# Routing pipeline of the expert loop deepened by one item: slot one-hots, row indices and gates made two items ahead

A Trainium2 kernel in raw Bass, reviewed for correctness before it was run.

## The reference

~~~python
import jax, jax.numpy as jnp
from jax import lax
import numpy as np
D_MODEL = 1024
BATCH = 1
SEQ = 512
DEPTH = 1
HEAD_DIM = 64
A_Q_HEADS = 8
A_KV_HEADS = 2
B_Q_HEADS = 8
B_KV_HEADS = 2
A_Q = A_Q_HEADS * HEAD_DIM
A_KV = A_KV_HEADS * HEAD_DIM
B_Q = B_Q_HEADS * HEAD_DIM
B_KV = B_KV_HEADS * HEAD_DIM
IN_COLS = A_Q + 2 * A_KV + B_Q + 2 * B_KV + 2 * D_MODEL
Q_BLOCK = 128
WINDOW = 128
GRID_W = 64
ROPE_THETA = 10000.0
N_EXPERTS = 32
TOP_K = 4
D_FF = 1024
SWIGLU_LIMIT = 7.0
SWIGLU_ALPHA = 1.702
MOE_BLOCK = 128
EPS = 1e-6
NEG_INF = -1e30
kernel_name = "hybrid_gated_gqa_window_sink_moe_encoder"
def rmsnorm(x, g):
    xf = x.astype(jnp.float32)
    y = xf * lax.rsqrt(jnp.mean(xf * xf, axis=-1, keepdims=True) + EPS)
    return (y * g.astype(jnp.float32)).astype(x.dtype)
def rope_rotate(x, cos, sin):
    half = x.shape[-1] // 2
    xf = x.astype(jnp.float32)
    x1, x2 = xf[..., :half], xf[..., half:]
    c = cos[:, None, :]
    s = sin[:, None, :]
    return jnp.concatenate([x1 * c - x2 * s, x2 * c + x1 * s], axis=-1).astype(x.dtype)
def rope_1d_tables(seq):
    pos = jnp.arange(seq, dtype=jnp.float32)
    inv = ROPE_THETA ** (-jnp.arange(0, HEAD_DIM, 2, dtype=jnp.float32) / HEAD_DIM)
    ang = pos[:, None] * inv[None, :]
    return jnp.cos(ang), jnp.sin(ang)
def rope_axial_tables(seq):
    rows = seq // GRID_W
    row = jnp.broadcast_to(jnp.arange(rows, dtype=jnp.float32)[:, None], (rows, GRID_W)).reshape(-1)
    col = jnp.broadcast_to(jnp.arange(GRID_W, dtype=jnp.float32)[None, :], (rows, GRID_W)).reshape(-1)
    axis_dim = HEAD_DIM // 2
    inv = ROPE_THETA ** (-jnp.arange(0, axis_dim, 2, dtype=jnp.float32) / axis_dim)
    ang = jnp.concatenate([row[:, None] * inv[None, :], col[:, None] * inv[None, :]], axis=-1)
    return jnp.cos(ang), jnp.sin(ang)
def global_axial_gqa(q, k, v, q_gain, k_gain, cos, sin):
    bsz, seq = q.shape[0], q.shape[1]
    q = rope_rotate(rmsnorm(q, q_gain), cos, sin)
    k = rope_rotate(rmsnorm(k, k_gain), cos, sin)
    groups = A_Q_HEADS // A_KV_HEADS
    nb = seq // Q_BLOCK
    scale = HEAD_DIM ** -0.5
    qb = q.reshape(bsz, nb, Q_BLOCK, A_KV_HEADS, groups, HEAD_DIM).transpose(1, 0, 2, 3, 4, 5)
    def one_block(qblk):
        s = jnp.einsum('bqkgd,bskd->bkgqs', qblk, k, preferred_element_type=jnp.float32) * scale
        p = jax.nn.softmax(s, axis=-1).astype(v.dtype)
        return jnp.einsum('bkgqs,bskd->bqkgd', p, v)
    o = lax.map(one_block, qb)
    return o.transpose(1, 0, 2, 3, 4, 5).reshape(bsz, seq, A_Q)
def window_sink_gqa(q, k, v, sink, cos, sin):
    bsz, seq = q.shape[0], q.shape[1]
    q = rope_rotate(q, cos, sin)
    k = rope_rotate(k, cos, sin)
    groups = B_Q_HEADS // B_KV_HEADS
    nb = seq // Q_BLOCK
    span = Q_BLOCK + 2 * WINDOW
    scale = HEAD_DIM ** -0.5
    qb = q.reshape(bsz, nb, Q_BLOCK, B_KV_HEADS, groups, HEAD_DIM)
    pad = ((0, 0), (WINDOW, WINDOW), (0, 0), (0, 0))
    kpad = jnp.pad(k, pad)
    vpad = jnp.pad(v, pad)
    kidx = jnp.arange(nb)[:, None] * Q_BLOCK + jnp.arange(span)[None, :]
    kwin = kpad[:, kidx]
    vwin = vpad[:, kidx]
    n = jnp.arange(nb)[:, None, None]
    qpos = n * Q_BLOCK + jnp.arange(Q_BLOCK)[None, :, None]
    kpos = n * Q_BLOCK - WINDOW + jnp.arange(span)[None, None, :]
    mask = (jnp.abs(kpos - qpos) <= WINDOW) & (kpos >= 0) & (kpos < seq)
    s = jnp.einsum('bnqkgd,bnjkd->bnkgqj', qb, kwin, preferred_element_type=jnp.float32) * scale
    s = jnp.where(mask[None, :, None, None], s, NEG_INF)
    sink_logit = jnp.broadcast_to(
        sink.astype(jnp.float32).reshape(1, 1, B_KV_HEADS, groups, 1, 1), s.shape[:-1] + (1,))
    p = jax.nn.softmax(jnp.concatenate([s, sink_logit], axis=-1), axis=-1)[..., :-1]
    o = jnp.einsum('bnkgqj,bnjkd->bnqkgd', p.astype(v.dtype), vwin)
    return o.reshape(bsz, seq, B_Q)
def clamped_swiglu(gu):
    gate, up = gu[..., :D_FF], gu[..., D_FF:]
    gate = jnp.minimum(gate, SWIGLU_LIMIT)
    up = jnp.clip(up, -SWIGLU_LIMIT, SWIGLU_LIMIT)
    return (up + 1.0) * (gate * jax.nn.sigmoid(SWIGLU_ALPHA * gate))
def moe(h, w_router, b_router, w_gate_up, b_gate_up, w_down, b_down):
    bsz, seq, d = h.shape
    T = bsz * seq
    hf = h.reshape(T, d)
    logits = jnp.einsum('td,de->te', hf, w_router, preferred_element_type=jnp.float32) \
        + b_router.astype(jnp.float32)
    top_vals, top_idx = lax.top_k(logits, TOP_K)
    gate = jax.nn.softmax(top_vals, axis=-1)
    A = T * TOP_K
    e_flat = top_idx.reshape(A)
    tok_flat = jnp.arange(A, dtype=jnp.int32) // TOP_K
    g_flat = gate.reshape(A)
    order = jnp.argsort(e_flat, stable=True)
    e_sorted = e_flat[order]
    counts = jnp.bincount(e_flat, length=N_EXPERTS)
    padded = (counts + MOE_BLOCK - 1) // MOE_BLOCK * MOE_BLOCK
    ends_p = jnp.cumsum(padded)
    starts_p = ends_p - padded
    starts = jnp.cumsum(counts) - counts
    rank = jnp.arange(A, dtype=jnp.int32) - starts[e_sorted]
    dest = starts_p[e_sorted] + rank
    n_blocks = -(-A // MOE_BLOCK) + N_EXPERTS
    R = n_blocks * MOE_BLOCK
    row_tok = jnp.full((R,), T, jnp.int32).at[dest].set(tok_flat[order])
    row_gate = jnp.zeros((R,), jnp.float32).at[dest].set(g_flat[order])
    block_exp = jnp.minimum(
        jnp.searchsorted(ends_p, jnp.arange(n_blocks) * MOE_BLOCK, side='right'), N_EXPERTS - 1)
    h_pad = jnp.concatenate([hf, jnp.zeros((1, d), hf.dtype)], axis=0)
    xs = h_pad[row_tok].reshape(n_blocks, MOE_BLOCK, d)
    def run_block(args):
        xb, e = args
        gu = xb @ w_gate_up[e] + b_gate_up[e]
        return clamped_swiglu(gu) @ w_down[e] + b_down[e]
    ys = lax.map(run_block, (xs, block_exp)).reshape(R, d)
    ys = ys.astype(jnp.float32) * row_gate[:, None]
    out = jax.ops.segment_sum(ys, row_tok, num_segments=T + 1)[:T]
    return out.astype(h.dtype).reshape(bsz, seq, d)
def setup_inputs(seed: int = 0) -> dict:
    key = jax.random.key(seed)
    ks = jax.random.split(key, 20)
    f32 = jnp.float32
    nrm = lambda k, shape: jax.random.normal(k, shape, dtype=f32)
    L, D, E, F = DEPTH, D_MODEL, N_EXPERTS, D_FF
    return {
        "x": nrm(ks[0], (BATCH, SEQ, D)),
        "g_mix": 1.0 + 0.02 * nrm(ks[1], (L, D)),
        "w_in": nrm(ks[2], (L, D, IN_COLS)) * D ** -0.5,
        "qa_norm": 1.0 + 0.02 * nrm(ks[3], (L, HEAD_DIM)),
        "ka_norm": 1.0 + 0.02 * nrm(ks[4], (L, HEAD_DIM)),
        "sink_b": 0.5 * nrm(ks[5], (L, B_Q_HEADS)),
        "w_branch_a": nrm(ks[6], (L, A_Q, D)) * A_Q ** -0.5,
        "w_branch_b": nrm(ks[7], (L, B_Q, D)) * B_Q ** -0.5,
        "w_out": nrm(ks[8], (L, D, D)) * D ** -0.5,
        "g_ffn": 1.0 + 0.02 * nrm(ks[9], (L, D)),
        "w_router": nrm(ks[10], (L, D, E)) * D ** -0.5,
        "b_router": 0.01 * nrm(ks[11], (L, E)),
        "w_gate_up": nrm(ks[12], (L, E, D, 2 * F)) * D ** -0.5,
        "b_gate_up": 0.01 * nrm(ks[13], (L, E, 2 * F)),
        "w_down": nrm(ks[14], (L, E, F, D)) * F ** -0.5,
        "b_down": 0.01 * nrm(ks[15], (L, E, D)),
        "g_final": 1.0 + 0.02 * nrm(ks[16], (D,)),
    }
def reference(x, g_mix, w_in, qa_norm, ka_norm, sink_b, w_branch_a, w_branch_b, w_out,
              g_ffn, w_router, b_router, w_gate_up, b_gate_up, w_down, b_down, g_final):
    bsz, seq, _ = x.shape
    cos_ax, sin_ax = rope_axial_tables(seq)
    cos_1d, sin_1d = rope_1d_tables(seq)
    splits = np.cumsum([A_Q, A_KV, A_KV, B_Q, B_KV, B_KV, D_MODEL]).tolist()
    for l in range(DEPTH):
        h = rmsnorm(x, g_mix[l])
        proj = h @ w_in[l]
        qa, ka, va, qb, kb, vb, gate_a, gate_b = jnp.split(proj, splits, axis=-1)
        qa = qa.reshape(bsz, seq, A_Q_HEADS, HEAD_DIM)
        ka = ka.reshape(bsz, seq, A_KV_HEADS, HEAD_DIM)
        va = va.reshape(bsz, seq, A_KV_HEADS, HEAD_DIM)
        qb = qb.reshape(bsz, seq, B_Q_HEADS, HEAD_DIM)
        kb = kb.reshape(bsz, seq, B_KV_HEADS, HEAD_DIM)
        vb = vb.reshape(bsz, seq, B_KV_HEADS, HEAD_DIM)
        oa = global_axial_gqa(qa, ka, va, qa_norm[l], ka_norm[l], cos_ax, sin_ax)
        ob = window_sink_gqa(qb, kb, vb, sink_b[l], cos_1d, sin_1d)
        merged = jax.nn.sigmoid(gate_a) * (oa @ w_branch_a[l]) \
            + jax.nn.sigmoid(gate_b) * (ob @ w_branch_b[l])
        x = x + merged @ w_out[l]
        h2 = rmsnorm(x, g_ffn[l])
        x = x + moe(h2, w_router[l], b_router[l], w_gate_up[l], b_gate_up[l], w_down[l], b_down[l])
    return rmsnorm(x, g_final)
_drawn_inputs = setup_inputs
def setup_inputs(seed=0):
    import zlib
    import numpy as np
    out = dict(_drawn_inputs(seed))
    spreads = {}
    factors = {'g_mix': 3.598,
     'qa_norm': 6.707,
     'ka_norm': 8.0,
     'sink_b': 64.0,
     'b_gate_up': 28.463,
     'b_down': 33.095,
     'g_final': 8.153,
     'g_ffn': 3.299,
     'b_router': 4.682}
    for name, (base, spread) in spreads.items():
        noise = np.random.default_rng([zlib.crc32(name.encode()), seed]).standard_normal(out[name].shape)
        drawn = base * np.exp(spread * noise) if base else spread * noise
        out[name] = __import__('jax').numpy.asarray(drawn.astype(out[name].dtype))
    for name, factor in factors.items():
        out[name] = (out[name] * factor).astype(out[name].dtype)
    return out
~~~

## The kernel before

This version passed the check below.

Parts that the change does not touch are left out, as marked.

~~~python
import numpy as np
import concourse.bass as bass
from concourse import mybir
from contextlib import ExitStack
SEQ, D, HD = 512, 1024, 64
NT, KD = SEQ // 128, D // 128
E, FF, TOPK = 32, 1024, 4
CAP = 96
PASSES = -(-SEQ // CAP)
EPS = 1e-6
SLOT = 2048
NRAW = 8
NSPLIT = 6
NIN, NIN_SPLIT = 4, 3
NCH = 12
def encoder_block(nc, x, g_mix, w_in, qa_norm, ka_norm, sink_b, w_branch_a, w_branch_b, w_out, g_ffn, w_router,
                  b_router, w_gate_up, b_gate_up, w_down, b_down, g_final, rope, h2buf, acc, bias_parts, out):
    F32, BF16, I32, F32R = mybir.dt.float32, mybir.dt.bfloat16, mybir.dt.int32, mybir.dt.float32r
    ALU, ACT, AX = mybir.AluOpType, mybir.ActivationFunctionType, mybir.AxisListType
    NEG = -1e30
    ROWS = SEQ + CAP
    JOBS = 16
    SCALE = HD ** -0.5
    ctx = ExitStack()
    with ctx:
        def sb(name, shape, dt=F32):
            return ctx.enter_context(nc.sbuf_tensor(name, shape, dt))
        def sem(name):
            return ctx.enter_context(nc.semaphore(name))
        ARENA = (nc.sbuf_usable_end - 196 * 1024) // 32 * 32
# ... lines 31 to 59 left out
        WO_RAW, WO_HI = (16, 24, 188, 32), (80, 88, 112, 40)
# ... lines 61 to 75 left out
        XT = at("XT", 178, [128, 2, KD, CAP], F32R)
# ... lines 77 to 89 left out
        iota_cap = sb("iota_cap", [128, CAP])
        part_mod = sb("part_mod", [128, CAP])
        erow = sb("erow", [128, E])
        passoff = sb("passoff", [128, 8])
        idle_row = sb("idle_row", [128, 1])
        idle_neg = sb("idle_neg", [128, 1])
        feats = sb("feats", [128, NT, E, 6], BF16)
        shared = sb("shared", [128, 512])
        rp = shared[:, :].rearrange("p (c t n) -> p c t n", t=4, n=32)
        posx = shared[:, 0:128].rearrange("p (c e) -> p c e", e=E)
        ex = shared[:, 128:256].rearrange("p (c e) -> p c e", e=E)
        onehot = shared[:, 256:448].bitcast(BF16).rearrange("p (c n) -> p c n", n=CAP)
        gains = sb("gains", [128, 2, HD])
        sink = sb("sink", [128, 8])
        brt = sb("brt", [128, E])
        gcol = sb("gcol", [128, KD])
        eps = sb("eps", [128, 1])
        warm = sb("warm", [128, 1])
        ss = sb("ss", [128, NT])
        rstd = sb("rstd", [128, NT])
        hs = sb("hs", [128, NT, 12])
        mx = sb("mx", [128, 4])
        negm = sb("negm", [128, 2, 4])
        esink = sb("esink", [128, 2, 4])
        psum_p = sb("psum_p", [128, 2, 4])
        rinv = sb("rinv", [128, 4])
        lg = sb("lg", [128, NT, E])
        m8 = sb("m8", [128, 8])
        m8x = sb("m8x", [128, 8])
        repl = sb("repl", [128, E])
        mask = sb("mask", [128, NT, E], BF16)
        negl = sb("negl", [128, NT])
        gsum = sb("gsum", [128, NT])
        cmax = sb("cmax", [128, 1])
        over = sb("over", [128, 8])
        npass = sb("npass", [128, 1])
        items_i = sb("items_i", [128, 2], I32)
        tgt = sb("tgt", [128, NT])
        sel = sb("sel", [96, CAP], BF16)
        f6 = sb("f6", [CAP, 6])
        s1 = sb("s1", [CAP, 1])
        s2 = sb("s2", [CAP, 1])
        idx = sb("idx", [CAP, 4], I32)
        gate_c = sb("gate_c", [CAP, 1])
        assert nc.sbuf_base <= ARENA
        ps = ctx.enter_context(nc.psum_tensor("ps", [128, 8, 512], F32))
        idx_ps = ps[0:CAP, 7, 448:454]
        ADDED = 3 * 16
        x_in = [sem(f"x_in{c}") for c in range(NT)]
        g_mix_in = sem("g_mix_in")
        consts_in = sem("consts_in")
        late_in = sem("late_in")
        chunk_in = [sem(f"chunk_in{s}") for s in range(NIN)]
        wo_in = [sem(f"wo_in{s}") for s in range(4)]
        expert_in = [sem(f"expert_in{s}") for s in range(NCH)]
        in_hi = sem("in_hi")
        in_lo = sem("in_lo")
        in_used = sem("in_used")
        branches_used = sem("branches_used")
        ex_hi = sem("ex_hi")
        ex_lo = sem("ex_lo")
        ex_used = sem("ex_used")
        pool_step = sem("pool_step")
        eps_set = sem("eps_set")
        ident_set = sem("ident_set")
        pool_past = sem("pool_past")
        zero_set = sem("zero_set")
        pool_consts = sem("pool_consts")
        part_mod_set = sem("part_mod_set")
        gcol_ps = sem("gcol_ps")
        gcol_ready = sem("gcol_ready")
        sq_done = sem("sq_done")
        rt_done = sem("rt_done")
        dve_step = sem("dve_step")
        xn_ready = sem("xn_ready")
        hT_ps = sem("hT_ps")
        hT_hi = sem("hT_hi")
        hT_lo = sem("hT_lo")
        proj_ps = sem("proj_ps")
        proj_out = sem("proj_out")
        hs_ready = sem("hs_ready")
        hrt_done = sem("hrt_done")
        rope_done = sem("rope_done")
        qT_ps = sem("qT_ps")
        qT_a = sem("qT_a")
        qT_d = sem("qT_d")
        scores_ps = sem("scores_ps")
# ... lines 177 to 213 left out
        bias_back = sem("bias_back")
        onehot_ready = sem("onehot_ready")
        idx_done = sem("idx_done")
        idx_ready = sem("idx_ready")
        gathered = sem("gathered")
        scattered = sem("scattered")
        xt_ps = sem("xt_ps")
        xt_hi = sem("xt_hi")
        xt_lo = sem("xt_lo")
        sel_ready = sem("sel_ready")
        gate_ready = sem("gate_ready")
        pair_ps = sem("pair_ps")
        clamp_ready = sem("clamp_ready")
# ... lines 227 to 229 left out
        hidT_hi = sem("hidT_hi")
        hidT_lo = sem("hidT_lo")
        down_begun = sem("down_begun")
        y_ready = sem("y_ready")
# ... lines 234 to 241 left out
        IN_CHUNKS, CHUNKS = 14, 18
# ... lines 243 to 252 left out
        def raw_slot(i, s):
            n = (i * NCH + s + NRAW - 2) % NRAW
            return raw[:, n, :] if isinstance(n, int) else raw[:, bass.ds(n, 1), :].rearrange("p one n -> p (one n)")
        def load_expert(sp, i, s, e):
            dst = raw_slot(i, s)
# ... lines 258 to 264 left out
        WW = 384
        block = ctx.enter_context(nc.Block())
        @block.sync
        def _(sp):
# ... lines 269 to 291 left out
            sp.wait_ge(wout_ps, 2 * NT)
            sp.wait_ge(scattered, ADDED)
            sp.dma_start(bias_tab[0:96, :], bias_parts).then_inc(bias_back, 16)
            for s in range(4, NRAW):
# ... lines 296 to 301 left out
            with sp.Fori(1, items) as i:
                for s in range(NCH):
                    sp.wait_ge(ex_lo, i * NCH + s - NRAW + 1)
                    load_expert(sp, i, s, i % E)
            sp.wait_ge(scattered, items * 16 + ADDED)
            acc_v = acc[0:SEQ, :].rearrange("(c p) n -> c p n", p=128)
            out_v = out.rearrange("b (c p) n -> (b c) p n", p=128)
# ... lines 309 to 315 left out
        def _(pool):
# ... lines 317 to 329 left out
            g.memset(part_mod[:, :], 999.0)
            g.memset(feats[:, :, :, 2:3], 1.0).then_inc(pool_step, 1)
            pool.wait_ge(pool_step, 2)
            g.affine_select(out=identb[:, :], in_=identb[:, :], compare_op=ALU.not_equal, fill=1.0, base=0,
# ... lines 334 to 347 left out
            g.iota(idle_neg[:, :], pattern=[[0, 1]], base=-SEQ, channel_multiplier=-1,
                   allow_small_or_imprecise_dtypes=True)
            g.iota(feats[:, :, :, 0:1], pattern=[[0, NT], [0, E], [0, 1]], base=0, channel_multiplier=1,
                   allow_small_or_imprecise_dtypes=True)
            g.iota(feats[:, :, :, 1:2], pattern=[[128, NT], [0, E], [0, 1]], base=0, channel_multiplier=0,
                   allow_small_or_imprecise_dtypes=True).then_inc(pool_consts, 1)
            pool.wait_ge(pool_consts, 1)
# ... lines 355 to 358 left out
            pool.wait_ge(zero_set, 1)
            pool.dma_start(h2buf[SEQ:ROWS, :], zeros[:, :]).then_inc(scattered, 16)
            pool.dma_start(acc[SEQ:ROWS, :], zeros[:, :]).then_inc(scattered, 16)
            for q in range(3):
                rows = slice(32 * q, 32 * q + 32)
                pool.dma_start(bias32[rows, 0:2 * FF], b_gate_up[0]).then_inc(bias_in, 16)
                pool.dma_start(bias32[rows, 2 * FF:3 * FF], b_down[0]).then_inc(bias_in, 16)
            pool.wait_ge(bias_in, 96)
            chain = [2]
            def link(ins):
                chain[0] += 1
                ins.then_inc(pool_step, 1)
                pool.wait_ge(pool_step, chain[0])
            part1, part2 = slice(32, 64), slice(64, 96)
            link(g.tensor_copy(bias_new[0:96, :], bias32[0:96, :]))
            for rows in (part1, part2):
# ... lines 375 to 378 left out
            pool.wait_ge(bias_ready, 1)
            pool.dma_start(bias_parts, bias_new[0:96, :]).then_inc(scattered, 16)
            pool.wait_ge(rows_stored, 2 * NT * 16)
            pool.wait_ge(scattered, ADDED)
            def gather(col):
                g.indirect_dma_start(out=xg, out_offset=None, in_=h2buf,
                                     in_offset=bass.IndirectOffsetOnAxis(ap=idx[:, col:col + 1], axis=0)
                                     ).then_inc(gathered, 16)
            pool.wait_ge(idx_ready, 1)
            gather(0)
            pool.wait_ge(items_ready, 1)
            items = pool.value_load(items_i[0:1, 0:1], min_val=E, max_val=E * PASSES)
            with pool.Fori(0, items, 4) as i4:
                for u in range(4):
                    pool.wait_ge(idx_ready, i4 + u + 2)
                    pool.wait_ge(xt_ps, i4 + u + 1)
                    pool.sem_inc(pool_past, 1)
                    gather((u + 1) % 4)
                    pool.wait_ge(scattered, 16 * (i4 + u) + ADDED)
                    pool.wait_ge(y_ready, 2 * (i4 + u) + 3)
                    pool.sem_inc(pool_past, 1)
                    g.indirect_dma_start(out=acc, out_offset=bass.IndirectOffsetOnAxis(ap=idx[:, u:u + 1], axis=0),
                                         in_=ysb, in_offset=None, compute_op=ALU.add).then_inc(scattered, 16)
        @block.scalar
        def _(act):
# ... lines 404 to 454 left out
            for grp in range(7):
                if grp == 3:
                    act.wait_ge(scattered, ADDED)
                if grp:
                    in_split_hi(2 * grp + 2)
# ... lines 460 to 590 left out
            def act_item(i, nxt):
# ... lines 592 to 611 left out
                act.wait_ge(ex_used, (i + 1) * NCH + NSPLIT)
                act.wait_ge(gate_ready, i + 1)
                act.wait_ge(scattered, 16 * i + ADDED)
                for t in range(2):
                    a.activation(ysb[:, t * 512:(t + 1) * 512], ps[0:CAP, 4 + t, :], ACT.Copy,
                                 scale=gate_c[:, 0:1]).then_inc(y_ready, 1)
            with act.Fori(0, last_item) as i:
                act_item(i, True)
# ... lines 620 to 629 left out
        def _(dve):
            v = nc.vector
            steps = [0]
            def link(ins):
                steps[0] += 1
                ins.then_inc(dve_step, 1)
                dve.wait_ge(dve_step, steps[0])
            for c in range(NT):
                dve.wait_ge(rt_done, c + 1)
# ... lines 639 to 661 left out
            for c in range(NT):
# ... lines 663 to 667 left out
                link(v.tensor_tensor(rt1, qk[:, c, 0:768], qk[:, c, 0:768], ALU.mult))
                v.tensor_reduce(hs[:, c, :], rt1.rearrange("p (h n) -> p h n", n=HD), AX.X,
                                ALU.add).then_inc(hs_ready, 1)
                dve.wait_ge(hrt_done, c + 1)
                link(v.reciprocal(hs[:, c, :], hs[:, c, :]))
# ... lines 673 to 678 left out
                for br in range(2):
# ... lines 680 to 689 left out
                    v.tensor_tensor(x1, x1, t2, ALU.subtract)
                    last = v.tensor_tensor(x2, x2, t1, ALU.add)
                last.then_inc(rope_done, 1)
                in_split_lo(2 * c + 9)
# ... lines 694 to 698 left out
            def row_max(j):
                w = SEQ if j < 8 else WW
                dve.wait_ge(scores_ps, j + 1)
                if j:
                    dve.wait_ge(negm_ready, j)
                link(v.reduce_max(mx[:, :], ps[:, 0:4, 0:w], AX.X))
                if j < 8:
                    v.tensor_scalar(negm[:, j % 2, :], mx[:, :], -SCALE, None, ALU.mult).then_inc(negm_ready, 1)
# ... lines 707 to 709 left out
            def diagonals(j):
                dve.wait_ge(exps_done, 4 * j + 4)
                total = psum_p[:, j % 2, :]
                if j >= 8:
                    dve.wait_ge(esink_done, j - 7)
                    link(v.tensor_tensor(total, total, esink[:, j % 2, :], ALU.add))
                if j:
                    dve.wait_ge(diag_ready, j)
# ... lines 718 to 766 left out
            for c in range(KD):
# ... lines 768 to 772 left out
                link(v.tensor_tensor(mtmp[:, c % 2, :], gT[:, 8 + c, :], ps[:, b + 1, :], ALU.mult))
                v.tensor_tensor(mT[:, c, :], mT[:, c, :], mtmp[:, c % 2, :], ALU.add).then_inc(merged, 1)
                merge_lo(c)
                if c in (4, 5):
# ... lines 777 to 779 left out
            def residual(n):
                c, t = n // 2, n % 2
                dve.wait_ge(wout_ps, n + 1)
                half = xs[:, c, t * 512:(t + 1) * 512]
                v.tensor_tensor(half, half, ps[:, 4 + n % 4, :], ALU.add).then_inc(x1_ready, 1)
            def norm(c):
                dve.wait_ge(rt2_done, c + 1)
# ... lines 787 to 797 left out
            def choose(c):
                dve.wait_ge(logits_ps, c + 1)
                link(v.tensor_tensor(lg[:, c, :], ps[:, 2 + c % 2, c * E:(c + 1) * E], brt[:, :], ALU.add))
                if c:
                    dve.wait_ge(mask_ready, c)
# ... lines 803 to 808 left out
            def softmax(c0, c1):
# ... lines 810 to 812 left out
                link(v.tensor_tensor(exs, exs, mask[:, c0:c1, :], ALU.mult))
                link(v.tensor_reduce(total, exs, AX.X, ALU.add))
                link(v.reciprocal(total, total))
                link(v.tensor_tensor(exs, exs, total.unsqueeze(2).to_broadcast([128, c1 - c0, E]), ALU.mult))
                for part in range(3, 6):
                    link(v.tensor_copy(feats[:, c0:c1, :, part], exs))
                    if part < 5:
                        link(v.tensor_tensor(exs, exs, feats[:, c0:c1, :, part], ALU.subtract))
            def ex_split_lo(i, s):
                dve.wait_ge(ex_hi, i * NCH + s + 1)
                v.tensor_tensor(split[:, s % NSPLIT, 1, :], raw_slot(i, s), split[:, s % NSPLIT, 0, :].bitcast(F32),
                                ALU.subtract).then_inc(ex_lo, 1)
            link(v.memset(m8x[:, :], 3e38))
            for n in range(4):
                residual(n)
            norm(0)
            norm(1)
            residual(4)
            residual(5)
            h2_out(0)
            norm(2)
            residual(6)
            choose(0)
            h2_out(1)
            ex_split_lo(0, 0)
            residual(7)
            h2_out(2)
            norm(3)
            choose(1)
            choose(2)
            h2_out(3)
            softmax(0, 3)
            choose(3)
            dve.wait_ge(pos_ps, 1)
            link(v.scalar_tensor_tensor(out=posx[:, :, :], in0=ps[:, 4, 0:128].rearrange("p (c e) -> p c e", e=E),
                                        scalar=1024.0, in1=mask[:, :, :], op0=ALU.add, op1=ALU.mult))
            v.tensor_scalar(posx[:, :, :], posx[:, :, :], -1024.0, None, ALU.add).then_inc(route_ready, 1)
            softmax(3, 4)
            dve.wait_ge(route_ready, 1)
            first = steps[0]
            def serve(i, n_link):
                e, b = i % E, i // E
                v.tensor_scalar(tgt[:, :], posx[:, :, bass.ds(e, 1)].rearrange("p c one -> p (c one)"),
                                passoff[:, bass.ds(b, 1)], None, ALU.subtract).then_inc(dve_step, 1)
                dve.wait_ge(dve_step, n_link)
                v.tensor_tensor(onehot, iota_cap[:, :].unsqueeze(1).to_broadcast([128, NT, CAP]),
                                tgt[:, :].unsqueeze(2).to_broadcast([128, NT, CAP]),
                                ALU.is_equal).then_inc(onehot_ready, 1)
            def index(n, n_link, col):
                dve.wait_ge(idx_done, n)
                v.tensor_copy(f6[:, :], idx_ps).then_inc(dve_step, 1)
                dve.wait_ge(dve_step, n_link)
                v.tensor_reduce(s1[:, :], f6[:, 0:2], AX.X, ALU.add)
                v.tensor_tensor(s2[:, :], f6[:, 2:3], idle_neg[0:CAP, :], ALU.mult).then_inc(dve_step, 1)
                dve.wait_ge(dve_step, n_link + 1)
                v.scalar_tensor_tensor(out=idx[:, col], in0=s2[:, :], scalar=idle_row[0:CAP, 0:1], in1=s1[:, :],
                                       op0=ALU.add, op1=ALU.add).then_inc(idx_ready, 1)
            def rows_lo(n):
                dve.wait_ge(xt_hi, n)
                for t in range(2):
                    last = v.tensor_tensor(XT[:, 1, 4 * t:4 * t + 4, :],
                                           ps[:, t, 0:4 * CAP].rearrange("p (k n) -> p k n", n=CAP),
                                           XT[:, 0, 4 * t:4 * t + 4, :].bitcast(F32), ALU.subtract)
                last.then_inc(xt_lo, 1)
            def hidden_lo(half, n):
                dve.wait_ge(hidT_hi, n)
                v.tensor_tensor(hidT[:, 1, 4 * half:4 * half + 4, :],
                                ps[:, 6 + half, 0:4 * CAP].rearrange("p (k n) -> p k n", n=CAP),
                                hidT[:, 0, 4 * half:4 * half + 4, :].bitcast(F32),
                                ALU.subtract).then_inc(hidT_lo, 1)
            serve(0, first + 1)
            index(1, first + 2, slice(0, 1))
            steps[0] = first + 3
            link(v.reduce_max(cmax[:, :], ps[:, 4, 128:160], AX.X))
            link(v.tensor_scalar(over[:, 0:PASSES - 1], passoff[:, 1:PASSES], cmax[:, 0:1], None, ALU.is_lt))
            link(v.tensor_reduce(npass[:, :], over[:, 0:PASSES - 1], AX.X, ALU.add))
            link(v.tensor_scalar(npass[:, :], npass[:, :], 1.0, float(E), ALU.add, ALU.mult))
            v.tensor_scalar(items_i[:, 1:2], npass[:, :], -1.0, None, ALU.add)
            v.tensor_copy(items_i[:, 0:1], npass[:, :]).then_inc(items_ready, 1)
            dve.wait_ge(items_ready, 1)
            last_item = dve.value_load(items_i[0:1, 1:2], min_val=E - 1, max_val=E * PASSES - 1)
            base = steps[0] - 3
            for s in range(1, 5):
                ex_split_lo(0, s)
            rows_lo(1)
            ex_split_lo(0, 5)
            PER = 7
            dve.sem_inc(hid_ready, 1)
            dve.sem_inc(hidT_lo, 1)
            def dve_item(i, nxt):
                at = i * PER + base + 3
                dve.wait_ge(idx_done, i + 1)
                serve(i + 1, at + 1)
                e = i % E
                dve.wait_ge(down_begun, i + 1)
                v.tensor_scalar(sel[:, :], part_mod[0:96, :], erow[0:96, bass.ds(e, 1)], None,
                                ALU.is_equal).then_inc(sel_ready, 1)
                ex_split_lo(i, 6)
                dve.wait_ge(y_ready, 2 * i + 1)
                dve.wait_ge(idx_ready, i + 1)
                v.tensor_reduce(gate_c[:, :], f6[:, 3:6], AX.X, ALU.add).then_inc(gate_ready, 1)
                ex_split_lo(i, 7)
                dve.wait_ge(gate_ready, i + 1)
                dve.wait_ge(scattered, 16 * i + ADDED - 32)
                index(i + 2, at + 2, bass.ds((i + 1) % 4, 1))
                ex_split_lo(i, 8)
                for half in range(2):
                    b = 2 * half
                    dve.wait_ge(pair_ps, 2 * i + half + 1)
                    dve.wait_ge(hid_ready, 2 * i + half + 1)
                    v.tensor_scalar(gc, ps[0:CAP, b, :], 7.0, None, ALU.min).then_inc(clamp_ready, 1)
                    v.tensor_scalar(uc, ps[0:CAP, b + 1, :], 7.0, -7.0, ALU.min, ALU.max).then_inc(dve_step, 1)
                    dve.wait_ge(dve_step, at + (4 if half == 0 else 6))
                    dve.wait_ge(clamp_ready, 2 * i + half + 1)
                    v.scalar_tensor_tensor(out=uc, in0=uc, scalar=1.0, in1=gc, op0=ALU.add,
                                           op1=ALU.mult).then_inc(dve_step, 1)
                    dve.wait_ge(dve_step, at + (5 if half == 0 else 7))
                    dve.wait_ge(sig_done, 2 * i + half + 1)
                    if half == 0:
                        dve.wait_ge(hidT_ps, 2 * i + 1)
                    v.tensor_tensor(hid[:, half * 512:(half + 1) * 512], uc, sg, ALU.mult).then_inc(hid_ready, 1)
                    if half == 0:
                        ex_split_lo(i, 9)
                        ex_split_lo(i, 10)
                        hidden_lo(0, 2 * i + 1)
                        ex_split_lo(i, 11)
                if nxt:
                    ex_split_lo(i + 1, 0)
                hidden_lo(1, 2 * i + 2)
                if nxt:
                    ex_split_lo(i + 1, 1)
                rows_lo(i + 2)
                if nxt:
                    for s in (2, 3, 4, 5):
                        ex_split_lo(i + 1, s)
            with dve.Fori(0, last_item) as i:
                dve_item(i, True)
            dve_item(last_item, False)
            dve.wait_ge(gfin_in, 16)
            links_done = last_item * PER + PER + base + 3
            for c in range(NT):
                dve.wait_ge(frt_done, c + 1)
                v.reciprocal(rstd[:, c:c + 1], ss[:, c:c + 1]).then_inc(dve_step, 1)
                dve.wait_ge(dve_step, links_done + c + 1)
                v.scalar_tensor_tensor(out=fin[:, c, :], in0=fin[:, c, :], scalar=rstd[:, c:c + 1], in1=gfin,
                                       op0=ALU.mult, op1=ALU.mult).then_inc(out_ready, 1)
        @block.tensor
        def _(pe):
            t_ = nc.tensor
            mm = t_.matmul
            def mm_split(dst, lhsT, rhs, start, stop):
                mm(dst, lhsT(0), rhs(0), start=start, stop=False)
                mm(dst, lhsT(0), rhs(1), start=False, stop=False)
                return mm(dst, lhsT(1), rhs(0), start=False, stop=stop)
            pe.wait_ge(ident_set, 1)
            pe.wait_ge(g_mix_in, 16)
# ... lines 969 to 1003 left out
            for n in range(12):
# ... lines 1005 to 1009 left out
                for u in range(4):
                    col = (4 * t + u) * 128
                    last = t_.transpose(ps[:, 4 + t, u * 128:(u + 1) * 128], qk[:, c, col:col + 128], ident[:, :])
                last.then_inc(qT_ps, 1)
            pe.wait_ge(qT_a, 6)
# ... lines 1015 to 1017 left out
            def scores(j):
                br, h = j // 8, j % 8
                if j:
                    pe.wait_ge(exps_done, 4 * j)
                r = slice(64 * (h % 2), 64 * (h % 2) + 64)
                q, k = qT[r, 6 * br + h // 2, :], qT[r, 6 * br + 4 + h // 4, :]
                for n in range(NT):
                    qn = q[:, n * 128:(n + 1) * 128]
                    if br == 0:
                        last = mm(ps[:, n, :], qn, k, start=True, stop=True)
                        continue
                    w = window(n)
                    c0 = (w[0] - n + 1) * 128
                    mm(ps[:, n, c0:c0 + 128 * len(w)], qn, k[:, w[0] * 128:(w[-1] + 1) * 128], start=True, stop=False)
                    mm(ps[:, n, 0:128], identb[:, :], (mask_lo if n else mask_all)[:, :], start=False, stop=False)
                    last = mm(ps[:, n, 256:384], identb[:, :], (mask_hi if n < NT - 1 else mask_all)[:, :],
                              start=False, stop=True)
                last.then_inc(scores_ps, 1)
            def values(j):
                br, h = j // 8, j % 8
                pe.wait_ge(diag_ready, j + 1)
                for kb in range(NT):
# ... lines 1040 to 1047 left out
                    for n in (range(NT) if br == 0 else window(kb)):
                        c0 = kb * 128 if br == 0 else (kb - n + 1) * 128
                        last = mm(ps[:, 4 + m % 3, n * 128:(n + 1) * 128], probs[:, j % 2, n, c0:c0 + 128],
                                  diag[:, n, :], start=True, stop=True)
                    last.then_inc(pT_ps, 1)
# ... lines 1053 to 1056 left out
                if br == 0:
                    for kb in range(NT):
                        if kb < 2:
                            pe.wait_ge(pT_a, 2 * j + kb + 1)
                        else:
                            pe.wait_ge(pT_d, 2 * j + kb - 1)
                        last = mm(o, v_sb[:, kb, vc:vc + 64], pT[:, kb, :], start=(kb == 0), stop=(kb == NT - 1))
                else:
                    pe.wait_ge(pT_a, 2 * j + 2)
                    for n in range(NT):
                        pe.wait_ge(pT_d, 2 * j + (1 if n < 2 else 2))
                        w = window(n)
                        for kb in w:
                            last = mm(o[:, n * 128:(n + 1) * 128], v_sb[:, kb, vc:vc + 64],
                                      pT[:, kb, n * 128:(n + 1) * 128], start=(kb == w[0]), stop=(kb == w[-1]))
                last.then_inc(pv_ps, 1)
# ... lines 1073 to 1114 left out
                    pe.wait_ge(h2T_a, c)
                    pe.wait_ge(h2T_d, c)
                for k in range(KD):
                    last = t_.transpose(ps[:, k // 4, (k % 4) * 128:(k % 4 + 1) * 128],
                                        xn2[c][:, k * 128:(k + 1) * 128], ident[:, :])
                last.then_inc(h2T_ps, 1)
            def router(c):
                pe.wait_ge(h2T_a, c + 1)
                pe.wait_ge(h2T_d, c + 1)
                if c >= 2:
                    pe.wait_ge(lg_ready, c - 1)
                for k in range(KD):
                    last = mm(ps[:, 2 + c % 2, c * E:(c + 1) * E], h2T[:, c % 2, k, :], wr[:, k, :],
                              start=(k == 0), stop=(k == KD - 1))
                last.then_inc(logits_ps, 1)
            for j in range(4):
                pe.wait_ge(wo_lo_done, j + 1)
                for n in range(4):
                    out_part(n, j)
            out_half(4)
            out_half(5)
            h2_transpose(0)
            out_half(6)
            router(0)
            h2_transpose(1)
            out_half(7)
            pe.wait_ge(wout_ps, 2 * NT)
            pe.sem_inc(ex_used, NSPLIT - 1)
            h2_transpose(2)
            router(1)
            router(2)
            h2_transpose(3)
            router(3)
            for c in range(NT):
                pe.wait_ge(mask_ready, c + 1)
                for d in range(c + 1):
                    mm(ps[:, 4, c * E:(c + 1) * E], (tri if d == c else onesb)[:, :], mask[:, d, :],
                       start=(d == 0), stop=(d == c))
            for d in range(NT):
                last = mm(ps[:, 4, 128:128 + E], onesb[:, :], mask[:, d, :], start=(d == 0), stop=(d == NT - 1))
            last.then_inc(pos_ps, 1)
            def slots(i, n):
                pe.wait_ge(onehot_ready, n)
                pe.wait_ge(hidT_lo, 2 * i - 1)
                for c in range(NT):
                    last = mm(idx_ps, onehot[:, c, :],
                              feats[:, c, bass.ds(i % E, 1), :].rearrange("p one f -> p (one f)"),
                              start=(c == 0), stop=(c == NT - 1))
                last.then_inc(idx_done, 1)
            def rows_in(n):
                pe.wait_ge(gathered, n * 16)
                for k in range(KD):
                    last = t_.transpose(ps[:, k // 4, (k % 4) * CAP:(k % 4 + 1) * CAP],
                                        xg[:, (k // 2) * 256 + k % 2:(k // 2 + 1) * 256:2], ident[0:CAP, 0:CAP])
                last.then_inc(xt_ps, 1)
            pe.wait_ge(onehot_ready, 1)
            for c in range(NT):
                last = mm(idx_ps, onehot[:, c, :], feats[:, c, 0, :], start=(c == 0), stop=(c == NT - 1))
            last.then_inc(idx_done, 1)
            pe.wait_ge(items_ready, 1)
            items = pe.value_load(items_i[0:1, 0:1], min_val=E, max_val=E * PASSES)
            rows_in(1)
            pe.wait_ge(bias_back, 16)
            pe.sem_inc(down_begun, 1)
            pe.sem_inc(hidT_ps, 1)
            with pe.Fori(0, items) as i:
                def hidden_T(half):
                    pe.wait_ge(hid_ready, 2 * i + half + 2)
                    if half:
                        pe.wait_ge(idx_ready, i + 2)
                    for k in range(4):
                        last = t_.transpose(ps[:, 6 + half, k * CAP:(k + 1) * CAP],
                                            hid[:, half * 512 + (k // 2) * 256 + k % 2:
                                                half * 512 + (k // 2 + 1) * 256:2],
                                            ident[0:CAP, 0:CAP])
                    last.then_inc(hidT_ps, 1)
                pe.wait_ge(xt_lo, i + 1)
                for half in range(2):
                    b = 2 * half
                    if half:
                        pe.wait_ge(hid_ready, 2 * i + 1)
                    for s in range(4 * half, 4 * half + 4):
                        pe.wait_ge(ex_lo, i * NCH + s + 1)
                        for k in range(2):
                            for t in range(2):
                                last = mm_split(ps[0:CAP, b + t, :], lambda p: XT[:, p, 2 * (s % 4) + k, :],
                                                lambda p: expert_w(s, p, k, t),
                                                start=(s % 4 == 0 and k == 0), stop=False)
                        last.then_inc(ex_used, 1)
                        if s == 2:
                            slots(i + 1, i + 2)
                        if s == 6:
                            hidden_T(0)
                    pe.wait_ge(sel_ready, i + 1)
                    for t in range(2):
                        col = t * FF + half * 512
                        last = mm(ps[0:CAP, b + t, :], sel[:, :], bias_tab[0:96, col:col + 512], start=False, stop=True)
                    last.then_inc(pair_ps, 1)
                pe.wait_ge(y_ready, 2 * i + 1)
                for t in range(2):
                    col = 2 * FF + t * 512
                    last = mm(ps[0:CAP, 4 + t, :], sel[:, :], bias_tab[0:96, col:col + 512], start=True, stop=False)
                last.then_inc(down_begun, 1)
                for half in range(2):
                    if half:
                        hidden_T(1)
                        rows_in(i + 2)
                    pe.wait_ge(hidT_lo, 2 * i + half + 2)
                    for s in range(8 + 2 * half, 10 + 2 * half):
                        pe.wait_ge(ex_lo, i * NCH + s + 1)
                        for k in range(2):
                            for t in range(2):
                                last = mm_split(ps[0:CAP, 4 + t, :], lambda p: hidT[:, p, 2 * (s - 8) + k, :],
                                                lambda p: expert_w(s, p, k, t),
                                                start=False, stop=(s == 11 and k == 1))
                        last.then_inc(ex_used, 1)
_INS = ['x', 'g_mix', 'w_in', 'qa_norm', 'ka_norm', 'sink_b', 'w_branch_a', 'w_branch_b', 'w_out', 'g_ffn', 'w_router',
        'b_router', 'w_gate_up', 'b_gate_up', 'w_down', 'b_down', 'g_final']
def rope_tables():
    grid = 64
    t = np.arange(SEQ)
    inv_ax = np.float32(10000.0) ** (-np.arange(0, HD // 2, 2, dtype=np.float32) / np.float32(HD // 2))
    inv_1d = np.float32(10000.0) ** (-np.arange(0, HD, 2, dtype=np.float32) / np.float32(HD))
    row, col = (t // grid).astype(np.float32), (t % grid).astype(np.float32)
    ax = np.concatenate([row[:, None] * inv_ax, col[:, None] * inv_ax], axis=-1).astype(np.float32)
    d1 = (t.astype(np.float32)[:, None] * inv_1d).astype(np.float32)
    return np.stack([np.cos(ax), np.sin(ax), np.cos(d1), np.sin(d1)], axis=1).astype(np.float32)
def kernel(**inputs):
    import concourse.bacc as _bacc
    from concourse.bass_utils import run_bass_kernel_spmd as _run
    nc = _bacc.Bacc("TRN2", target_bir_lowering=False, num_devices=1)
    f32 = mybir.dt.float32
    arrays, args = {}, []
    for name in _INS:
        a = np.ascontiguousarray(inputs[name])
        arrays[f"in_{name}"] = a
        args.append(nc.dram_tensor(f"in_{name}", a.shape, mybir.dt.from_np(a.dtype), kind="ExternalInput").ap())
    tables = rope_tables()
    arrays["rope_tables"] = tables
    args.append(nc.dram_tensor("rope_tables", tables.shape, f32, kind="ExternalInput").ap())
    args.append(nc.dram_tensor("h2_rows", (SEQ + CAP, D), f32, kind="Internal").ap())
    args.append(nc.dram_tensor("sum_rows", (SEQ + CAP, D), f32, kind="Internal").ap())
    args.append(nc.dram_tensor("bias_parts", (E * 3, 3 * D), mybir.dt.bfloat16, kind="Internal").ap())
    args.append(nc.dram_tensor("out", (1, SEQ, D), f32, kind="ExternalOutput").ap())
# ... lines 1259 to 1262 left out
~~~

## The change

The change makes the row indices for an expert item one item earlier, so that the gather of the next item's rows no longer waits for an index computed in the same trip. A second one-hot and index round runs before the loop, and each trip then serves item `i + 2` instead of `i + 1`. Because `f6` no longer belongs to the current item when its gate is needed, the gate is reduced inside `index` into a four-column ring `gates`, beside the `idx` ring. Each trip then copies its own column into `gate_c`.

~~~diff
--- before.py
+++ after.py
@@ -129,8 +129,9 @@
         f6 = sb("f6", [CAP, 6])
         s1 = sb("s1", [CAP, 1])
         s2 = sb("s2", [CAP, 1])
         idx = sb("idx", [CAP, 4], I32)
+        gates = sb("gates", [CAP, 4])
         gate_c = sb("gate_c", [CAP, 1])
         assert nc.sbuf_base <= ARENA
         ps = ctx.enter_context(nc.psum_tensor("ps", [128, 8, 512], F32))
         idx_ps = ps[0:CAP, 7, 448:454]
@@ -862,8 +863,9 @@
                 dve.wait_ge(idx_done, n)
                 v.tensor_copy(f6[:, :], idx_ps).then_inc(dve_step, 1)
                 dve.wait_ge(dve_step, n_link)
                 v.tensor_reduce(s1[:, :], f6[:, 0:2], AX.X, ALU.add)
+                v.tensor_reduce(gates[:, col], f6[:, 3:6], AX.X, ALU.add)
                 v.tensor_tensor(s2[:, :], f6[:, 2:3], idle_neg[0:CAP, :], ALU.mult).then_inc(dve_step, 1)
                 dve.wait_ge(dve_step, n_link + 1)
                 v.scalar_tensor_tensor(out=idx[:, col], in0=s2[:, :], scalar=idle_row[0:CAP, 0:1], in1=s1[:, :],
                                        op0=ALU.add, op1=ALU.add).then_inc(idx_ready, 1)
@@ -881,9 +883,12 @@
                                 hidT[:, 0, 4 * half:4 * half + 4, :].bitcast(F32),
                                 ALU.subtract).then_inc(hidT_lo, 1)
             serve(0, first + 1)
             index(1, first + 2, slice(0, 1))
-            steps[0] = first + 3
+            serve(1, first + 4)
+            dve.wait_ge(idx_ready, 1)
+            index(2, first + 5, slice(1, 2))
+            steps[0] = first + 6
             link(v.reduce_max(cmax[:, :], ps[:, 4, 128:160], AX.X))
             link(v.tensor_scalar(over[:, 0:PASSES - 1], passoff[:, 1:PASSES], cmax[:, 0:1], None, ALU.is_lt))
             link(v.tensor_reduce(npass[:, :], over[:, 0:PASSES - 1], AX.X, ALU.add))
             link(v.tensor_scalar(npass[:, :], npass[:, :], 1.0, float(E), ALU.add, ALU.mult))
@@ -900,22 +905,22 @@
             dve.sem_inc(hid_ready, 1)
             dve.sem_inc(hidT_lo, 1)
             def dve_item(i, nxt):
                 at = i * PER + base + 3
-                dve.wait_ge(idx_done, i + 1)
-                serve(i + 1, at + 1)
+                dve.wait_ge(idx_done, i + 2)
+                serve(i + 2, at + 1)
                 e = i % E
                 dve.wait_ge(down_begun, i + 1)
                 v.tensor_scalar(sel[:, :], part_mod[0:96, :], erow[0:96, bass.ds(e, 1)], None,
                                 ALU.is_equal).then_inc(sel_ready, 1)
                 ex_split_lo(i, 6)
                 dve.wait_ge(y_ready, 2 * i + 1)
-                dve.wait_ge(idx_ready, i + 1)
-                v.tensor_reduce(gate_c[:, :], f6[:, 3:6], AX.X, ALU.add).then_inc(gate_ready, 1)
+                v.tensor_copy(gate_c[:, :], gates[:, bass.ds(i % 4, 1)]).then_inc(gate_ready, 1)
                 ex_split_lo(i, 7)
                 dve.wait_ge(gate_ready, i + 1)
-                dve.wait_ge(scattered, 16 * i + ADDED - 32)
-                index(i + 2, at + 2, bass.ds((i + 1) % 4, 1))
+                dve.wait_ge(idx_ready, i + 2)
+                dve.wait_ge(scattered, 16 * i + ADDED - 16)
+                index(i + 3, at + 2, bass.ds((i + 2) % 4, 1))
                 ex_split_lo(i, 8)
                 for half in range(2):
                     b = 2 * half
                     dve.wait_ge(pair_ps, 2 * i + half + 1)
@@ -1154,9 +1159,9 @@
                 last = mm(ps[:, 4, 128:128 + E], onesb[:, :], mask[:, d, :], start=(d == 0), stop=(d == NT - 1))
             last.then_inc(pos_ps, 1)
             def slots(i, n):
                 pe.wait_ge(onehot_ready, n)
-                pe.wait_ge(hidT_lo, 2 * i - 1)
+                pe.wait_ge(hidT_lo, 2 * i - 3)
                 for c in range(NT):
                     last = mm(idx_ps, onehot[:, c, :],
                               feats[:, c, bass.ds(i % E, 1), :].rearrange("p one f -> p (one f)"),
                               start=(c == 0), stop=(c == NT - 1))
@@ -1170,8 +1175,13 @@
             pe.wait_ge(onehot_ready, 1)
             for c in range(NT):
                 last = mm(idx_ps, onehot[:, c, :], feats[:, c, 0, :], start=(c == 0), stop=(c == NT - 1))
             last.then_inc(idx_done, 1)
+            pe.wait_ge(onehot_ready, 2)
+            pe.wait_ge(idx_ready, 1)
+            for c in range(NT):
+                last = mm(idx_ps, onehot[:, c, :], feats[:, c, 1, :], start=(c == 0), stop=(c == NT - 1))
+            last.then_inc(idx_done, 1)
             pe.wait_ge(items_ready, 1)
             items = pe.value_load(items_i[0:1, 0:1], min_val=E, max_val=E * PASSES)
             rows_in(1)
             pe.wait_ge(bias_back, 16)
@@ -1180,9 +1190,9 @@
             with pe.Fori(0, items) as i:
                 def hidden_T(half):
                     pe.wait_ge(hid_ready, 2 * i + half + 2)
                     if half:
-                        pe.wait_ge(idx_ready, i + 2)
+                        pe.wait_ge(idx_ready, i + 3)
                     for k in range(4):
                         last = t_.transpose(ps[:, 6 + half, k * CAP:(k + 1) * CAP],
                                             hid[:, half * 512 + (k // 2) * 256 + k % 2:
                                                 half * 512 + (k // 2 + 1) * 256:2],
@@ -1201,9 +1211,9 @@
                                                 lambda p: expert_w(s, p, k, t),
                                                 start=(s % 4 == 0 and k == 0), stop=False)
                         last.then_inc(ex_used, 1)
                         if s == 2:
-                            slots(i + 1, i + 2)
+                            slots(i + 2, i + 3)
                         if s == 6:
                             hidden_T(0)
                     pe.wait_ge(sel_ready, i + 1)
                     for t in range(2):
~~~

## The check

The check is the build for the chip, then a run in the instruction-level simulator with its race detector on. The run must end, and the outputs must be finite and agree with the reference within bounds. The ways it can end:

A. it passes
B. a data race: two accesses to the same memory (SBUF, PSUM or DRAM) that nothing orders, a PSUM bank conflict among them
C. a semaphore race: a wait that different increments can meet, or an increment or clear that is not ordered with a wait and can change what the wait sees
D. deadlock or hang: instructions wait on each other for ever, whether the build finds the cycle, the simulator stops, or the run times out
E. NaN or inf turns up in an output or on the way
F. wrong values: finite, but they differ from the reference by more than the check allows
G. a read of memory that was never written or still holds another tile's data, or an access out of bounds
H. the build refuses the kernel: no space, an operand or instruction that the hardware rules do not allow, or a check of the builder such as low-precision accumulation
I. the chip stops the program with an error

## The review, before the run

The main risk is that every count in the loop moves by one, so each was checked with numbers.

**`dve_step`.** `serve(0)` ends at first+1 and `index(1)` at first+3. `serve(1, first + 4)` adds one and `index(2, first + 5, ...)` adds two, which gives `steps[0] = first + 6`. The new gate reduction adds no increment, so `PER = 7` still holds: one for serve, two for index, four for the clamps. `links_done` follows from `base`.

**`onehot` and `tgt`.** `serve(i + 2)` waits `idx_done, i + 2`. The PE preamble gives two and each trip one, so this means slots(i+1) has finished reading. In the preamble, `index(1)` has waited `idx_done` 1 before `serve(1)` writes. The PE's own wait on `onehot_ready` also orders the old read of `tgt`.

**`idx_ps`, bank 7.** Engines must be kept apart here by bank and quadrant (the Trainium skill, "PSUM — Partial Sum Buffer").
- The second preamble matmul waits `idx_ready, 1`, so the first DVE read is over.
- In the loop, `slots(i + 2, i + 3)` waits `onehot_ready` i+3, which the DVE issues after its previous index.
- `hidT_lo, 2 * i - 3` with argument i+2 is 2i+1, the old threshold. With the pre-increment of one, that is the second `hidden_lo` of trip i−1.
- `hidden_T(1)` waits `idx_ready, i + 3`, the index made in this trip, before it writes bank 7.

**`idx` ring.** Trip i writes column (i+2)%4, last used by item i−2. That scatter is done at 16(i−1)+ADDED, which is `16 * i + ADDED - 16`. The gather of i−2 has long been consumed by `rows_in`. At i = 0 the threshold is 32, met by the initial stores. Those are already known complete through `bias_back` and `down_begun`.

**`gates` ring.** `index(i + 3)` writes column (i+2)%4 for item i+2, and trip i reads `gates[:, bass.ds(i % 4, 1)]`. Items 0 and 1 come from the preamble. A same-engine read after write needs a semaphore (the Trainium skill, "VectorE: DVE Perf Modes"). The `s2` instruction behind the reduction increments `dve_step`, and that value is waited on, just as already covers `s1`. A reused column was read four items earlier, behind a `gate_ready` wait.

**`f6`, `s1`, `s2`.** The removed `idx_ready, i + 1` is replaced by `idx_ready, i + 2` before `index`, so the previous final index instruction has finished before `s1` and `s2` are rewritten. The preamble has `idx_ready, 1` for the same purpose. `gate_c` is still written only after `y_ready, 2 * i + 1`.

**Deadlock.** Each raised wait on `idx_done`, `onehot_ready` and `idx_ready` meets an increment from the same trip position. The tighter scatter wait adds no cycle: the DVE has already waited `y_ready` 2i+1, and ACT produced that value only after `scattered` 16(i−1)+ADDED. In the preamble, neither the second PE round nor the second DVE round depends on `items_ready`.

**Last trip.** `onehot_ready`, `idx_done` and `idx_ready` all end at items+2, the highest value waited for. `serve(items + 1)` reaches pass column at most 193//32 = 6 of eight in `passoff`. The Pool's final gather uses item `items`, whose index exists and names idle rows.

**Values.** The gate is the same fp32 sum of the same three parts. `feats` is complete before the first serve, and expert 1 is a valid static index.

**Build.** The new reduction's dynamic output column has the same form as `idx[:, col]`. `gates` takes 16 bytes per partition, against `assert nc.sbuf_base <= ARENA`. The visible small tensors come to about 7 KiB. If the usable end is 208 KiB, the arena leaves 12 KiB, though some allocations are not shown.

The place of least trust is the bank-7 hand-over among `slots`, `index` and `hidden_T(1)`, and after that the unseen SBUF slack.

Chances: A 87, B 4, C 2, D 2, E 0.5, F 1.5, G 1, H 2, I 0.

Forecast: A.

## The result

The version passed the check.

## Which parts matter

Each of these was run through the same check:

- the change without its part at lines 904 to 905 (from `dve.wait_ge(idx_done, i + 1)`) of the kernel before: gave wrong values ("output 0 (1, 512, 1024): relative error 9.206e-01 (under 2e-2 is asked for); farthest at (0, 135, 323): -12.14873218536377 for 30.152191162109375")
- the change without its part at lines 912 to 1158 (from `dve.wait_ge(idx_ready, i + 1)`) of the kernel before: failed with a data race ("RaceCondition: Single-core race (core 0) / WRITE(idx) without proper synchronization with prior op READ(idx) that updates gathered to 32, but this WRITE only waited on gathered >= 16. / Prior Instruction I-525 :  PL DMACopy out=[dt.float32@xg_97_set:[[1024, 96], [1, 1024]]] in=[dt.float32@h2_rows_set:[[1024, 608], [1, 1024]], dt.int32@idx_set+1:[[4, 96], [1, 1]], R[Pool_last_index_523]] queue=qPoolDynamic mode=Copy oob_is_err=True cce_op=AluOpType.bypass single_packet=False ant_dge_precooked=False  update:S[gathered]+=16")
- the change without its part at lines 1174 to 1174 (from `pe.wait_ge(items_ready, 1)`) of the kernel before: deadlocked ("DeadlockException: Deadlock detected! / simulate(): machine quiescent with 18 timeline(s) still parked — deadlock: /   core 0 I-1103: parked on SemWait { wait: SyncWait { sync_type: semaphore, id: 202, ant_name: Some("xt_ps"), wait_mode: sem_ge_imm, wait_value: Some(1), wait_reg: None }, receive_overhead_ns: 8 }")

## Why

The change holds because the served item, the preamble count, the ring column and the slot matmul moved together by one item. The runs with a part left out settle three of these places.

**One-hot against features.** Trip `i` now calls `serve(i + 2, at + 1)`, and the PE multiplies that one-hot with the features chosen by `slots(i + 2, i + 3)`. Without the part at lines 904 to 905, the one-hot belongs to item i+1 and the features to item i+2. That run gave wrong values, relative error 9.206e-01. It did not report a race. By count, the older wait `idx_done, i + 1` in that run was still covered, because `index` in the previous trip had already waited for i+2. The served item is what broke the output.

**The `idx` ring.** Trip `i` writes `bass.ds((i + 2) % 4, 1)`. Column (i+2)%4 was last used by item i−2, whose scatter is covered by `dve.wait_ge(scattered, 16 * i + ADDED - 16)`. Without the part at lines 912 to 1158, trip 0 writes column (0+1)%4 = 1, which the preamble has already filled. The Pool's second gather reads that column and raises `gathered` to 32. The race report names exactly this: a write to `idx` that "only waited on gathered >= 16".

That part also holds the read of the gate ring and the `hidT_lo` edit, so the run does not separate them. By count, leaving `2 * i - 1` beside `slots(i + 2, i + 3)` would ask for 2i+3. In PE order `slots` stands at `s == 2` and `hidden_T(0)` at `s == 6`. In trip 0 only the pre-increment of one exists, so the PE would wait for `hidden_lo` results that need its own later transposes. This was not run alone.

**The preamble.** In DVE order, `index(2, first + 5, slice(1, 2))` waits for `idx_done` 2, and the increment of `items_ready` comes after it. In PE order, the second slot round now comes before `pe.wait_ge(items_ready, 1)`. Without that round, the PE stops at `items_ready` with `idx_done` at 1, and the next slot matmul stands behind that wait. The DVE waits for the PE's second `idx_done`, and the PE waits for the DVE's `items_ready`. That run deadlocked. The parked wait on `xt_ps` is a consequence, since `rows_in(1)` also stands behind `items_ready`.

**`f6` and the gate.** `f6` is already a later item's when a gate is needed. `index` therefore reduces `f6[:, 3:6]` into `gates[:, col]`, and the trip copies column i%4. The reduction precedes the `s2` instruction, whose `dve_step` increment is waited for. The write to `s1` relies on the same arrangement.

**Bank 7.** `slots` waits for `onehot_ready` i+3, which the DVE issues after the previous index round has read `idx_ps`. `hidden_T(1)` waits for `idx_ready, i + 3`. It also waits for `hid_ready` 2i+3, which the DVE raises after this trip's `index`, so that order exists twice by count.

**Step counts.** `steps[0] = first + 6` matches three increments per preamble round, and `PER = 7` is unchanged because the gate reduction carries no increment.

The evidence does not settle whether each raised wait is needed. By count, `idx_done, i + 2` and `idx_ready, i + 3` are already implied. From the second trip on, the tighter `scattered` wait follows from `y_ready, 2 * i + 1` if that semaphore starts at one, in lines not shown; in the first trip it follows from `bias_back` and `down_begun`. None of these was run alone.

## On a chip

The pass shows neither the time on a chip nor whether the earlier index shortens the loop; no run above measures this. The new gate reduction has no semaphore of its own and rests on the completion of the DVE instruction behind it, an order that the code relied on before for `s1`; no chip run is shown.

## The review in hindsight

The forecast was right, and the deciding step was counting each shifted number to its producer. The review took `hidT_lo, 2 * i - 3` with argument i+2 to be 2i+1. It derived the ring column as "(i+2)%4, last used by item i−2", and checked that "neither the second PE round nor the second DVE round depends on `items_ready`". The last two are the places where runs with a part left out gave a race and a deadlock.

The pairing of `serve(i + 2)` with `slots(i + 2, i + 3)`, whose loss gave wrong values, appears only through the wait counts. The review does not say that the one-hot and the features must name the same item. It called the bank-7 hand-over the least trusted place without noting that `hid_ready` already orders `hidden_T(1)` behind the index. The condition on SBUF room was left open and was settled by the build.

## What to carry to other kernels

When a pipeline is made one item deeper, list every place that names the item: the producer, the consumer's operand, the ring column and the prologue round, and check for each whether it shifts with the producer or stays with the item it named before, as the gate copy, the gather and the scatter columns do here. A producer that lags its consumer by one item can give wrong values with no race reported, so check which item each operand belongs to as well as the semaphores. An added prologue round needs its half on every engine that takes part in the round, placed before any wait that the other engine's later code must satisfy. A ring column must be traced to its last reader, indirect DMAs included.
